# A change to a kernel

A Trainium2 kernel in raw Bass. Each change is traced through the code before it is run; then its result is given, and at the end why.

## The inputs

From the reference program:

~~~python
D_MODEL = 2048
BATCH = 1
SEQ = 256
DEPTH = 1
CHUNK = 64
HEAD_DIM = 128
N_MIX_HEADS = D_MODEL // HEAD_DIM
SB_HEADS = N_MIX_HEADS // 2
RET_HEADS = N_MIX_HEADS - SB_HEADS
SB_WIDTH = SB_HEADS * HEAD_DIM
RET_WIDTH = RET_HEADS * HEAD_DIM
MIX_WIDTH = SB_WIDTH + RET_WIDTH
IN_WIDTH = 3 * SB_WIDTH + 4 * RET_WIDTH
Q_BLOCK = 128
ROPE_THETA = 10000.0
PEER_HEADS = 8
PEER_KEYS = 128
PEER_EXPERTS = PEER_KEYS * PEER_KEYS
PEER_KEY_DIM = 256
PEER_HALF = PEER_KEY_DIM // 2
PEER_TOPK = 16
PEER_TOKEN_BLOCK = 128
LN_EPS = 1e-5
NORM_EPS = 1e-6
DEEPNORM_ALPHA = (2.0 * DEPTH) ** 0.25
DEEPNORM_BETA = (8.0 * DEPTH) ** -0.25
kernel_name = 'hybrid_sb_retention_peer_block'
_drawn_inputs = setup_inputs
def setup_inputs(seed: int = 0) -> dict:
    key = jax.random.key(seed)
    ks = jax.random.split(key, 14)
    f32 = jnp.float32
    def nrm(k, shape, scale):
        return scale * jax.random.normal(k, shape, f32)
    return {
        'x': jax.random.normal(ks[0], (BATCH, SEQ, D_MODEL), f32),
        'w_in': nrm(ks[1], (DEPTH, D_MODEL, IN_WIDTH), D_MODEL ** -0.5),
        'sb_norm_w': 1.0 + nrm(ks[2], (DEPTH, SB_WIDTH), 0.02),
        'ret_norm_w': 1.0 + nrm(ks[3], (DEPTH, RET_WIDTH), 0.02),
        'w_out': nrm(ks[4], (DEPTH, MIX_WIDTH, D_MODEL), DEEPNORM_BETA * MIX_WIDTH ** -0.5),
        'ln1_w': 1.0 + nrm(ks[5], (DEPTH, D_MODEL), 0.02),
        'ln1_b': nrm(ks[6], (DEPTH, D_MODEL), 0.02),
        'w_pq': nrm(ks[7], (DEPTH, D_MODEL, PEER_HEADS * PEER_KEY_DIM), D_MODEL ** -0.5),
        'sub_keys': nrm(ks[8], (DEPTH, PEER_HEADS, 2, PEER_KEYS, PEER_HALF), PEER_HALF ** -0.5),
        'expert_u': nrm(ks[9], (DEPTH, PEER_EXPERTS, D_MODEL), D_MODEL ** -0.5),
        'expert_v': nrm(ks[10], (DEPTH, PEER_EXPERTS, D_MODEL), DEEPNORM_BETA),
        'ln2_w': 1.0 + nrm(ks[11], (DEPTH, D_MODEL), 0.02),
        'ln2_b': nrm(ks[12], (DEPTH, D_MODEL), 0.02),
    }
def setup_inputs(seed=0):
    import zlib
    import numpy as np
    out = dict(_drawn_inputs(seed))
    spreads = {}
    factors = {'ret_norm_w': 3.145, 'ln2_w': 8.46, 'ln2_b': 8.457, 'sb_norm_w': 2.842}
    for name, (base, spread) in spreads.items():
        noise = np.random.default_rng([zlib.crc32(name.encode()), seed]).standard_normal(out[name].shape)
        drawn = base * np.exp(spread * noise) if base else spread * noise
        out[name] = __import__('jax').numpy.asarray(drawn.astype(out[name].dtype))
    for name, factor in factors.items():
        out[name] = (out[name] * factor).astype(out[name].dtype)
    return out
~~~

## The kernel

This version passes the check below. Parts that the changes do not touch are left out, as marked.

~~~python
from contextlib import ExitStack
import numpy as np
import concourse.bass as bass
from concourse import mybir
P = 128
SEQ, D = 256, 2048
TB = SEQ // P
KT = D // P
HD = 128
SBH, RTH = 8, 8
INW = 3 * SBH * HD + 4 * RTH * HD
CHUNK = 64
# ... lines 13 to 16 left out
COLS = 512
ALPHA = 2.0 ** 0.25
LN_EPS, NORM_EPS = 1e-5, 1e-6
# ... lines 20 to 22 left out
G_IN, G_OUT, G_PQ = INW // COLS, D // COLS, D // COLS
Q_OUT = G_IN * KT
Q_PQ = Q_OUT + G_OUT * KT
Q_U = Q_PQ + G_PQ * KT
Q_V = Q_U + NT * 4
RAWS, SPLITS = 4, 4
# ... lines 29 to 39 left out
HALF = KT // 2
ROWS = 4
DMA1, DMA4 = 16, 16 * ROWS
F_X, F_MIX, F_X1, F_Q = 0, 8, 16, 24
def layer_kernel(nc, x, w_in, sb_norm_w, ret_norm_w, w_out, ln1_w, ln1_b, w_pq, sub_keys,
# ... lines 45 to 48 left out
    with ctx:
        base = 16512
        def at(name, shape, dt, offset):
            return nc.alloc_sbuf_tensor_at(name, [P, *shape], dt, offset=offset)
        A_HI, A_LO = base, base + 16384
        RAW, SPL = base + 32768, base + 49152
        KEEP = base + 65536
        W0 = 98272
        act_hi = at("act_hi", [KT, SEQ], f32r, A_HI)
        act_lo = at("act_lo", [KT, SEQ], f32r, A_LO)
        raw = at("raw", [RAWS, 2, COLS], f32, RAW)
        split_hi = at("split_hi", [SPLITS, COLS], f32r, SPL)
        split_lo = at("split_lo", [SPLITS, COLS], f32r, SPL + 8192)
        small = at("small", [2, P], f32, KEEP)
        picks_t = at("picks_t", [3, SEQ], f32, KEEP + 1024)
        stats = at("stats", [256], f32, KEEP + 4096)
        moments = at("moments", [TB, RTH, 2], f32, W0 + 127616)
# ... lines 66 to 71 left out
        wexp = at("wexp", [NT, SEQ], f32, W0)
        proj = at("proj", [TB, INW], f32, W0)
        x_nat = at("x_nat", [TB, D], f32, W0 + 57344)
        mixed = at("mixed", [TB, D], f32, W0 + 73728)
        x1_cols = at("x1_cols", [TB, D], f32, W0 + 73728)
        cst = at("cst", [4608], f32, W0 + 90112)
        norm_w = at("norm_w", [D], f32, W0 + 108544)
        qk_t = at("qk_t", [2, 2, SEQ], f32, W0 + 116736)
        z_sb = at("z_sb", [384], f32, W0 + 120832)
        soft_l = at("soft_l", [384], f32, W0 + 122368)
        soft_p = at("soft_p", [384], f32, W0 + 123904)
        stage = at("stage", [2, TB, HD], f32, W0 + 125440)
        scales = at("scales", [2], f32, W0 + 127488)
        bn_sb = at("bn_sb", [TB, SBH * 6], f32, W0 + 127744)
# ... lines 86 to 91 stand in the diff
        keys_t = at("keys_t", [SETS, PKEYS], f32, W0 + 49152)
        keys_nat = at("keys_nat", [SETS, HD], f32, W0 + 90112)
        scores = at("scores", [TB, SETS, PKEYS], f32, W0 + 98304)
        T0 = W0 + 114688
        idx_f = at("idx_f", [TB * PH, 2, TOPK], f32, T0 + 2048)
        best = at("best", [TB * PH, TOPK], f32, T0 + 4096)
        pos_u = at("pos_u", [TB * PH, TOPK], u32, T0 + 5120)
        pos_f = at("pos_f", [2, TB * PH, TOPK], f32, T0 + 6144)
        pos_i = at("pos_i", [2, TB * PH, TOPK], u32, T0 + 8192)
# ... lines 101 to 105 left out
        head_s = at("head_s", [2, 2, PKEYS], f32, W0 + 90112)
        head_i = at("head_i", [2, 2, TOPK], u32, W0 + 92160)
        head_b = at("head_b", [2, TOPK], f32, W0 + 92416)
        head_p = at("head_p", [2, TOPK], u32, W0 + 92544)
# ... lines 110 to 112 left out
        y_out = at("y_out", [TB, D], f32, W0)
        ps = ctx.enter_context(nc.psum_tensor("ps", [P, 8, COLS], f32))
        x1_dram = nc.dram_tensor("x1_dram", (P, TB, D), f32, kind="Internal").ap()
# ... lines 116 to 123 left out
        def sem(name):
            return ctx.enter_context(nc.semaphore(name))
        raw_ready = [sem(f"raw_ready{i}") for i in range(RAWS)]
        hi_ready = sem("hi_ready")
        lo_ready = sem("lo_ready")
        split_free = sem("split_free")
        acc_free = sem("acc_free")
# ... lines 131 to 138 left out
        rot_ready = sem("rot_ready")
        scales_ready, staged, qk_out = sem("scales_ready"), sem("staged"), sem("qk_out")
        soft_abs, soft_exp, soft_max, gate_weighted = (
            sem(n) for n in ("soft_abs", "soft_exp", "soft_max", "gate_weighted"))
        keys_turned, keys_out = sem("keys_turned"), sem("keys_out")
        qk_turned, q_out, k_out = sem("qk_turned"), sem("q_out"), sem("k_out")
        z_ready, c_ready, o_ready, o_out = sem("z_ready"), sem("c_ready"), sem("o_ready"), sem("o_out")
        z_masked, soft_ready, spm_ready, la_ready, a_ready = (
# ... lines 147 to 153 stand in the diff
        picks_turned, picks_ready = sem("picks_turned"), sem("picks_ready")
        dist_ready, hot_ready, weighted, gate_ready, gates_free = (
            sem(n) for n in ("dist_ready", "hot_ready", "weighted", "gate_ready", "gates_free"))
        ranked, set_staged, set_kept = sem("ranked"), sem("set_staged"), sem("set_kept")
        ones_ready, late_used = sem("ones_ready"), sem("late_used")
        abs_ready, carried = sem("abs_ready"), sem("carried")
# ... lines 160 to 166 stand in the diff
        y_ready = sem("y_ready")
        v_chain, a_chain, g_chain = sem("v_chain"), sem("a_chain"), sem("g_chain")
        MEAN, VAR, RSTD, NHALF, SHIFT, BN = 0, 16, 48, 80, 112, 160
        class Chain:
            def __init__(self, eng, s):
                self.eng, self.sem, self.n = eng, s, 0
            def step(self, instruction):
                self.n += 1
                instruction.then_inc(self.sem, 1)
                self.eng.wait_ge(self.sem, self.n)
            def add(self, instruction):
                self.n += 1
                instruction.then_inc(self.sem, 1)
# ... lines 180 to 190 left out
        PQ_RAW = Q_PQ // 8 * DMA1
        U_RAW = PQ_RAW + (Q_U - Q_PQ) // 8 * DMA4
# ... lines 193 to 197 left out
        def _(sp):
            def dense(view, first_q, g, wait):
                for kk in range(KT // 2):
                    if wait or kk >= RAWS:
                        sp.wait_ge(lo_ready, g * KT + first_q + 2 * kk + 2 - 2 * RAWS)
                    sp.dma_start(raw[:, kk % RAWS, :, :], view[:, 2 * kk:2 * kk + 2, bass.ds(g * COLS, COLS)]
                                 ).then_inc(raw_ready[kk % RAWS], 16)
            def out_pair(pair):
                for n in range(4 * HALF // 2):
                    kind, g, k = n // HALF, n % HALF // (HALF // 2), n % (HALF // 2)
                    sp.wait_ge(lo_ready, Q_OUT + pair * 4 * HALF + 2 * n + 2 - 2 * RAWS)
                    sp.dma_start(raw[:, n % RAWS, :, :],
                                 w_out_v[:, kind * HALF + 2 * k:kind * HALF + 2 * k + 2,
                                         (2 * pair + g) * COLS:(2 * pair + g + 1) * COLS]
                                 ).then_inc(raw_ready[n % RAWS], 16)
            def by_rows(g, wait):
                for kk in range(KT // 2):
                    if wait or kk >= RAWS:
                        sp.wait_ge(lo_ready, g * KT + Q_PQ + 2 * kk + 2 - 2 * RAWS)
                    c = 2 * kk % 8
                    for r in range(ROWS):
                        sp.dma_start(raw[32 * r:32 * r + 32, kk % RAWS, :, :],
                                     w_pq_v[kk // 4, r, :, c:c + 2, bass.ds(g * COLS, COLS)]
                                     ).then_inc(raw_ready[kk % RAWS], 16)
            def u_half(i, k):
                j = i * 2 + k // 2
                for r in range(ROWS):
                    sp.dma_start(raw[32 * r:32 * r + 32, k, :, :].rearrange("p a (b d) -> p (a b) d", b=2),
                                 u_rows[k % 2, r, :, bass.ds(j * 4, 4), :]).then_inc(raw_ready[k], 16)
# ... lines 227 to 230 left out
            def v_half(j, hf, slot):
                sp.dma_start(raw[:, slot, :, :].rearrange("p a b -> p (a b)"),
                             v_v[bass.ds(j * P, P), hf * 1024:hf * 1024 + 1024]).then_inc(raw_ready[slot], 16)
# ... lines 234 to 253 left out
            sp.wait_ge(x1_ready, 3)
# ... lines 255 to 258 left out
            for k in range(RAWS):
                sp.wait_ge(lo_ready, Q_U - 2 * RAWS + 2 * k + 2)
# ... lines 261 to 266 left out
            def v_pairs(first, end):
                with sp.Fori(first, end) as i:
                    for n in range(RAWS):
                        sp.wait_ge(lo_ready, i * 8 + (Q_V + 2 * n + 2 - 2 * RAWS))
                        v_half(i * 2 + n // 2, n % 2, n)
            v_pairs(1, 3)
            sp.wait_ge(split_free, Q_V + SPLITS)
# ... lines 274 to 291 left out
        def _(pe):
            pe.sem_inc(split_free, SPLITS)
            def turn(fill, sources):
                if fill >= 4:
                    pe.wait_ge(turn_done, fill - 3)
                for i, s in enumerate(sources):
                    last = nc.tensor.transpose(ps[:, 4 + fill % 4, i * P:(i + 1) * P], s, ident)
                last.then_inc(turned, 1)
            def three(acc, l_hi, l_lo, r_hi, r_lo, first, last):
                nc.tensor.matmul(acc, l_hi, r_hi, start=first, stop=False)
                nc.tensor.matmul(acc, l_hi, r_lo, start=False, stop=False)
                return nc.tensor.matmul(acc, l_lo, r_hi, start=False, stop=last)
            def dense(g, parity, after=None):
                pe.wait_ge(acc_free, g + 1)
                for k in range(KT):
                    pe.wait_ge(lo_ready, g * KT + (k + 1))
                    for b in range(TB):
                        c = slice(b * P, (b + 1) * P)
                        last = three(ps[:, 2 * parity + b, :], act_hi[:, k, c], act_lo[:, k, c],
                                     split_hi[:, k % SPLITS, :], split_lo[:, k % SPLITS, :], k == 0, k == KT - 1)
                    last.then_inc(split_free, 1)
# ... lines 313 to 324 left out
            def sb_head(it):
                def after(k):
                    if k == AT_TURN:
                        pe.wait_ge(staged, it + 1)
                        pe.wait_ge(qk_out, it)
                        for n in range(4):
                            last = nc.tensor.transpose(ps[:, 4, n * P:(n + 1) * P], stage[:, n // 2, n % 2, :], ident)
                        last.then_inc(qk_turned, 1)
# ... lines 333 to 358 left out
            pe.wait_ge(acc_free, G_IN + 2)
            pe.wait_ge(rot_ready, 2 * TB)
            def rt_cols(it, kind):
                first = (3 * SBH + kind * RTH + it) * HD
# ... lines 363 to 367 left out
            def turn_qk(it):
# ... lines 369 to 371 left out
                for n in range(4):
                    last = nc.tensor.transpose(ps[:, banks(it)[0], n * P:(n + 1) * P],
                                               proj[:, n % 2, rt_cols(it, n // 2)], ident)
                last.then_inc(qk_turned, 1)
# ... lines 376 to 395 left out
                    turn_qk(s)
                if 0 <= s - 1 < RT_FIRST:
                    z_product(s - 1)
                if 0 <= s - 2 < RT_FIRST:
                    values(s - 2)
            def turn_mixed(kind):
                for f in range(4):
                    b, col = f // 2, (kind * HALF + f % 2 * 4) * P
# ... lines 404 to 411 stand in the diff
                        k, n = kind * HALF + kk, s * HALF + kk
                        pe.wait_ge(lo_ready, Q_OUT + (2 * pair + kind) * 2 * HALF + n + 1)
                        for b in range(TB):
                            c = slice(b * P, (b + 1) * P)
                            last = three(ps[:, 2 * s + b, :], act_hi[:, k, c], act_lo[:, k, c],
                                         split_hi[:, n % SPLITS, :], split_lo[:, n % SPLITS, :], k == 0, k == KT - 1)
                        last.then_inc(split_free, 1)
                        if after:
                            after(n)
# ... lines 421 to 425 left out
                    z_product(it - 1)
                if it < RTH:
                    turn_qk(it)
            pe.wait_ge(q_out, RT_FIRST)
            pe.wait_ge(k_out, RT_FIRST)
            pe.wait_ge(a_ready, SBH + RT_FIRST)
            pe.wait_ge(o_out, SBH + RT_FIRST)
            turn_mixed(0)
# ... lines 434 to 441 stand in the diff
                    last = nc.tensor.transpose(ps[:, 4 + f, i * P:(i + 1) * P], keys_nat[:, 4 * f + i, :], ident)
                last.then_inc(keys_turned, 1)
            pe.wait_ge(keys_out, 4)
            def turn_x1(f):
                if f % 2 == 0:
                    pe.wait_ge(x1_ready, f // 2 + 1) if f < 6 else pe.wait_ge(x1_last, 1)
                b, k = fill_place(f)
                turn(F_X1 + f, [x1_cols[:, b, (k + i) * P:(k + i + 1) * P] for i in range(4)])
            def second_half(k):
                if k < 4:
                    turn_x1(4 + k)
                if k == HALF - 1:
                    pe.wait_ge(turn_done, F_X1 + 8)
            for f in range(4):
                turn_x1(f)
            pe.wait_ge(turn_done, F_X1 + 4)
            first = G_IN + G_OUT
            dense(first, 0, second_half)
            dense(first + 1, 1)
            with pe.Fori(1, G_PQ // 2) as i:
                for s in range(2):
                    dense(i * 2 + (first + s), s)
            pe.wait_ge(acc_free, G_IN + G_OUT + G_PQ + 2)
# ... lines 465 to 467 left out
            for f in range(8):
                if f >= 2:
                    pe.wait_ge(sc_out, f - 1)
                for i in range(4):
                    s, b = f % 4 * 4 + i, f // 4
                    last = nc.tensor.matmul(ps[:, 2 + f % 2, i * P:(i + 1) * P], q_t[:, s, b * P:(b + 1) * P],
                                            keys_t[:, s, :], start=True, stop=True)
                last.then_inc(sc_ready, 1)
            def score_pair(pair, after=None):
                for q in range(8):
                    if q % 4 == 0:
                        pe.wait_ge(score_free, pair * 2 + (q // 4 + 1))
                    pe.wait_ge(lo_ready, pair * 8 + (Q_U + q + 1))
                    for i in range(4):
                        last = three(ps[:, q // 4, 0:SEQ], split_hi[:, q % SPLITS, i * P:(i + 1) * P],
                                     split_lo[:, q % SPLITS, i * P:(i + 1) * P], act_hi[:, q % 4 * 4 + i, :],
                                     act_lo[:, q % 4 * 4 + i, :], q % 4 == 0 and i == 0, q % 4 == 3 and i == 3)
                    last.then_inc(split_free, 1)
                    if after:
                        after(q)
            def picks_after(q):
                if q == 5:
                    pe.wait_ge(topk_done, 1)
                    for a, bank, col in ((0, 2, 0), (1, 3, 0), (2, 2, SEQ)):
                        for b in range(TB):
                            last = nc.tensor.transpose(ps[:, bank, col + b * P:col + (b + 1) * P],
                                                       pick_n[:, a, b, :], ident)
                    last.then_inc(picks_turned, 1)
            def gates_after(n0):
                def after(q):
                    if q % 4 == 1:
# ... lines 499 to 501 left out
                        for i in range(4):
                            last = nc.tensor.matmul(ps[:, 2 + parity, i * P:(i + 1) * P], hot[:, parity, 1, i, :],
                                                    hot[:, parity, 0, i, :], start=True, stop=True)
                        last.then_inc(gate_ready, 1)
# ... lines 506 to 515 left out
            def value_tile(n0, t, first, last_tile):
                pe.wait_ge(w_lo, (n0 // 4 + t + 1) if isinstance(n0, int) else n0 // 4 + (t + 1))
                for q in range(4 * t, 4 * t + 4):
                    if first and q < 2:
                        pe.wait_ge(score_free, NT + q + 1)
                    pe.wait_ge(lo_ready, n0 + (Q_V + q + 1))
                    for b in range(TB):
                        c = slice(b * P, (b + 1) * P)
                        last = three(ps[:, b * 4 + q % 4, :], whalf_hi[:, t, c], whalf_lo[:, t, c],
                                     split_hi[:, q % SPLITS, :], split_lo[:, q % SPLITS, :], first, last_tile)
                    last.then_inc(split_free, 1)
# ... lines 527 to 535 left out
            pe.wait_ge(lo_ready, Q_V + NT * 4)
            for b in range(TB):
                c = slice(b * P, (b + 1) * P)
                for q in range(4):
                    last = three(ps[:, b * 4 + q, :], whalf_hi[:, 1, c], whalf_lo[:, 1, c], split_hi[:, q, :],
                                 split_lo[:, q, :], False, True)
                last.then_inc(values_ready, 1)
        @block.scalar
        def _(act):
            chain = Chain(act, a_chain)
            act.sem_inc(acc_free, 2)
            act.sem_inc(score_free, 2)
            def split(n, q, values=False, by_rows=False):
                if q % 2 == 0 and by_rows:
                    act.wait_ge(raw_ready[q // 2], PQ_RAW + (n - Q_PQ) // 8 * DMA4 + DMA4)
                elif q % 2 == 0:
                    start = (V_RAW - Q_V * DMA1 // 8) if values else 0
                    act.wait_ge(raw_ready[q // 2], n * (DMA1 // 8) + (start + DMA1))
                act.wait_ge(split_free, n + (q + 1))
                nc.scalar.activation(split_hi[:, q % SPLITS, :], raw[:, q // 2, q % 2, :], ACT.Copy
                                     ).then_inc(hi_ready, 1)
# ... lines 557 to 564 left out
            def mixed_hi(kind):
                for f in range(4):
                    act.wait_ge(turned, F_MIX + 4 * kind + f + 1)
# ... lines 568 to 571 left out
            def turned_hi(first, begin=0, end=8):
                for f in range(first + begin, first + end):
                    act.wait_ge(turned, f + 1)
                    fb, k = fill_place(f - first)
                    nc.scalar.activation(act_hi[:, k:k + 4, fb * P:(fb + 1) * P],
                                         ps[:, 4 + f % 4, :].rearrange("p (k t) -> p k t", k=4), ACT.Copy
                                         ).then_inc(turn_hi, 1)
# ... lines 579 to 581 left out
            def to_proj(g, parity):
                act.wait_ge(split_free, g * KT + (KT + SPLITS))
                nc.scalar.activation(proj[:, :, bass.ds(g * COLS, COLS)], ps[:, 2 * parity:2 * parity + 2, :],
                                     ACT.Copy).then_inc(acc_free, 1)
# ... lines 586 to 588 left out
            def sb_head(it):
                def after(q):
# ... lines 591 to 619 left out
            act.wait_ge(acc_free, G_IN + 2)
            def queries_out(it):
# ... lines 622 to 624 left out
                nc.scalar.activation(qk_t[:, it % 2, 0, :], ps[:, bank, 0:256], ACT.Copy).then_inc(q_out, 1)
            def result_out(it):
                act.wait_ge(o_ready, SBH + it + 1)
                bank = it % 2 * 4 + 3 if it < RT_FIRST else 7
                nc.scalar.activation(mixed[:, :, (SBH + it) * HD:(SBH + it + 1) * HD],
                                     ps[:, bank, 0:256].rearrange("p (b d) -> p b d", b=TB), ACT.Copy
                                     ).then_inc(o_out, 1)
            gate_cols = slice(INW - RTH * HD, INW)
# ... lines 633 to 637 left out
                if 0 <= s - 2 < RT_FIRST:
                    result_out(s - 2)
            mixed_hi(0)
            for n in range(4, 20):
                split(Q_OUT + n // 8 * 8, n % 8)
                it = RT_FIRST + n - 4
                if it < RTH:
                    queries_out(it)
                if RT_FIRST <= it - 2 < RTH:
# ... lines 647 to 653 stand in the diff
                                     ACT.Copy).then_inc(keys_out, 1)
            def scale_last(n, buf):
                act.wait_ge(shift_ready, n + 1)
                part = x_piece(buf, 3)
                nc.scalar.activation(part, part, ACT.Identity, scale=stats[:, RSTD + TB - 1:RSTD + TB],
                                     bias=stats[:, SHIFT:SHIFT + 1]).then_inc(last_scaled, 1)
            scale_last(0, x_nat)
            turned_hi(F_X1, 0, 4)
            def second_half(q):
                if q < 8:
                    turned_hi(F_X1, q, q + 1)
            def to_q(g, parity):
                n = g - G_IN - G_OUT
                act.wait_ge(split_free, g * KT + KT + SPLITS)
                nc.scalar.activation(q_nat[:, :, n * COLS:(n + 1) * COLS], ps[:, 2 * parity:2 * parity + 2, :],
                                     ACT.Copy).then_inc(acc_free, 1)
            for g in range(G_IN + G_OUT, G_IN + G_OUT + G_PQ - 1):
                dense_group(g, g % 2, to_q, second_half if g == G_IN + G_OUT else None, True)
            g = G_IN + G_OUT + G_PQ - 1
            for q in range(4, 16):
                split(g * KT + q // 8 * 8, q % 8, by_rows=True)
            to_q(g, g % 2)
            def split_u(pair, q, part_a):
                act.wait_ge(dve_turned, turned_at(q // 2, pair))
                act.wait_ge(split_free, pair * 8 + (Q_U + q + 1))
                src = u_cols[:, q // 2, q % 2, :] if part_a else ps[:, 4 + q % 4, :]
                nc.scalar.activation(split_hi[:, q % SPLITS, :], src, ACT.Copy).then_inc(hi_ready, 1)
            def gelu(pair, t, is_late):
                act.wait_ge(split_free, pair * 8 + (Q_U + SPLITS + 4 * t + 4))
# ... lines 683 to 700 left out
            def keep_set(n, s):
# ... lines 702 to 705 left out
                nc.scalar.activation(pos_u[:, bass.ds(n, 1), :].rearrange("p a k -> p (a k)"), head_p[:, s, :],
                                     ACT.Copy).then_inc(set_kept, 1)
# ... lines 708 to 724 left out
            act.sem_inc(late_used, 2)
            act.sem_inc(set_kept, 2)
            for f in range(8):
                act.wait_ge(sc_ready, f + 1)
                nc.scalar.activation(scores[:, f // 4, f % 4 * 4:f % 4 * 4 + 4, :].rearrange("p s k -> p (s k)"),
                                     ps[:, 2 + f % 2, :], ACT.Copy).then_inc(sc_out, 1)
# ... lines 731 to 758 left out
            def split_w(n, t, static=False):
                act.wait_ge(split_free, n + (Q_V + SPLITS + 4 * t - 4) if static or t > 0 else n + (Q_V + SPLITS - 4))
# ... lines 761 to 784 left out
        def _(dve):
            chain = Chain(dve, v_chain)
            vec = nc.vector
            def split(n, q):
                dve.wait_ge(hi_ready, n + (q + 1))
                vec.tensor_tensor(split_lo[:, q % SPLITS, :], raw[:, q // 2, q % 2, :],
                                  split_hi[:, q % SPLITS, :].bitcast(f32), ALU.subtract).then_inc(lo_ready, 1)
# ... lines 792 to 796 left out
            def turned_lo(first, order, begin=0, end=8):
                for f in range(first + begin, first + end):
                    dve.wait_ge(turn_hi, order * 8 + f - first + 1)
                    fb, k = fill_place(f - first)
                    vec.tensor_tensor(act_lo[:, k:k + 4, fb * P:(fb + 1) * P],
                                      ps[:, 4 + f % 4, :].rearrange("p (k t) -> p k t", k=4),
                                      act_hi[:, k:k + 4, fb * P:(fb + 1) * P].bitcast(f32), ALU.subtract
                                      ).then_inc(turn_done, 1)
# ... lines 805 to 809 left out
            def sb_head(it):
                def after(q):
                    if q == AT_Z + 4:
                        dve.wait_ge(soft_abs, it + 1)
                        vec.tensor_tensor(z_sb[:, :], ps[:, 5, 0:384], masked, ALU.subtract).then_inc(z_masked, 1)
                    if q == AT_Z + 7:
# ... lines 816 to 818 left out
                        vec.scalar_tensor_tensor(out=soft_p[:, :], in0=z_sb[:, :], scalar=0.0, in1=soft_l[:, :],
                                                 op0=ALU.max, op1=ALU.add).then_inc(soft_max, 1)
                        dve.wait_ge(soft_max, it + 1)
                        vec.tensor_tensor(soft_p[:, :], soft_p[:, :], causal, ALU.mult).then_inc(spm_ready, 1)
                    if q == AT_SUMS + 4:
                        dve.wait_ge(c_ready, it + 1)
                        vec.tensor_tensor(soft_p[:, :], z_sb[:, :], ps[:, 6, 0:384], ALU.subtract).then_inc(la_ready, 1)
# ... lines 826 to 834 left out
            dve.wait_ge(acc_free, G_IN + 2)
# ... lines 836 to 852 left out
            def sb_variances():
# ... lines 854 to 857 left out
                dve.wait_ge(v_chain, chain.n)
# ... lines 859 to 861 left out
                vec.scalar_tensor_tensor(out=own, in0=own, scalar=NORM_EPS, in1=var, op0=ALU.add, op1=ALU.add
                                         ).then_inc(var_ready, 1)
            def sb_norm(b):
                dve.wait_ge(rstd_ready, 1)
# ... lines 866 to 868 left out
                vec.tensor_tensor(mixed[:, b, sb], mixed[:, b, sb], norm_w[:, sb], ALU.mult).then_inc(sb_ready, 1)
# ... lines 870 to 887 left out
            def head_variances():
                dve.wait_ge(v_chain, chain.n)
                for it in range(RT_FIRST, RTH):
                    head_moments(it)
                dve.wait_ge(v_chain, chain.n)
                vec.tensor_scalar(stats[:, VAR:VAR + TB * RTH].rearrange("p (b h) -> p b h", b=TB),
                                  moments[:, :, :, 1], NORM_EPS, None, ALU.add).then_inc(var_ready, 1)
            NORM_STEPS = TB * 5
            def norm_step(step):
                b, part = step // 5, step % 5
                if part < 4:
                    if step == 0:
                        dve.wait_ge(rstd_ready, 2)
# ... lines 901 to 905 left out
                else:
                    dve.wait_ge(v_chain, chain.n)
                    dve.wait_ge(gate_weighted, TB)
                    ret = slice(SBH * HD, D)
                    vec.tensor_tensor(mixed[:, b, ret], mixed[:, b, ret], proj[:, b, INW - RTH * HD:INW], ALU.mult
                                      ).then_inc(mixed_ready, 1)
            def mixed_lo(kind):
                for f in range(4):
                    dve.wait_ge(turn_hi, HALF + 4 * kind + f + 1)
                    k = kind * HALF + f % 2 * 4
                    part = act_hi[:, k:k + 4, f // 2 * P:(f // 2 + 1) * P]
                    vec.tensor_tensor(act_lo[:, k:k + 4, f // 2 * P:(f // 2 + 1) * P],
                                      ps[:, 4 + f, :].rearrange("p (k t) -> p k t", k=4), part.bitcast(f32),
                                      ALU.subtract).then_inc(turn_done, 1)
            mixed_lo(0)
            dve.wait_ge(v_chain, chain.n)
            for it in range(RT_FIRST):
                head_moments(it)
            for n in range(4, 20):
                split(Q_OUT + n // 8 * 8, n % 8)
# ... lines 926 to 928 left out
                if RT_FIRST <= it - 1 < RTH:
                    decayed(it - 1)
                if RT_FIRST <= it - 3 < RTH:
                    head_stats(it - 3)
                if it == RTH + 3:
                    head_variances()
                if it > RTH + 3 and it - RTH - 4 < NORM_STEPS:
                    norm_step(it - RTH - 4)
# ... lines 937 to 968 stand in the diff
                chain.step(vec.scalar_tensor_tensor(out=part, in0=part, scalar=stats[:, MEAN + 2 * blk:MEAN + 2 * blk + 1],
                                                    in1=w[:, cols], op0=ALU.subtract, op1=ALU.mult))
                if turned_cols:
                    for r in range(ROWS):
                        some = slice(256 * r, 256 * r + 256)
                        last = vec.scalar_tensor_tensor(out=strided(x_piece(x1_cols, n))[:, r, :, :],
                                                        in0=part[:, some].rearrange(runs, c=8),
                                                        scalar=stats[:, RSTD + blk:RSTD + blk + 1],
                                                        in1=b_[:, cols][:, some].rearrange(runs, c=8),
                                                        op0=ALU.mult, op1=ALU.add)
# ... lines 979 to 990 stand in the diff
                    turned_lo(F_X1, 2, q, q + 1)
            dense_group(G_IN + G_OUT, second_half)
            with dve.Fori(1, G_PQ - 1) as i:
                dense_group(i + (G_IN + G_OUT))
            g = G_IN + G_OUT + G_PQ - 1
            for q in range(4, 16):
                split(g * KT + q // 8 * 8, q % 8)
            for f in range(8):
# ... lines 999 to 1001 left out
            def split_u(pair, q):
                dve.wait_ge(hi_ready, pair * 8 + (Q_U + q + 1))
                vec.tensor_tensor(split_lo[:, q % SPLITS, :], ps[:, 4 + q % 4, :],
                                  split_hi[:, q % SPLITS, :].bitcast(f32), ALU.subtract).then_inc(lo_ready, 1)
            def turn_u(pair, k, part_a=False):
                dve.wait_ge(raw_ready[k], pair * DMA4 + (U_RAW + DMA4))
                if part_a:
                    if not (isinstance(pair, int) and pair == 0):
                        dve.wait_ge(lo_ready, pair * 8 + (Q_U + 2 * k - 6))
                    dst = u_cols[:, k, :, :]
                else:
                    if not (isinstance(pair, int) and pair == PAIRS_A and k < 2):
                        dve.wait_ge(lo_ready, pair * 8 + (Q_U + 2 * k - 2))
                    dst = ps[:, 4 + k % 2 * 2:6 + k % 2 * 2, :]
                vec.transpose(dst.rearrange("p a (c g i) -> p g (a c) i", g=4, i=32),
                              raw[:, k, :, :].rearrange("p a (b c q) -> p (a b) c q", b=2, c=8)
# ... lines 1018 to 1023 left out
            class LoopChain:
                def __init__(self, i, first, steps):
                    self.i, self.first, self.steps, self.n = i, first, steps, 0
                def add(self, instruction):
                    self.n += 1
                    instruction.then_inc(v_chain, 1)
                    return self.n
                def until(self, n):
                    dve.wait_ge(v_chain, self.i * self.steps + (self.first + n))
                    dve.sem_inc(carried, 1)
# ... lines 1034 to 1040 left out
            def rank_set(lc, n, s):
# ... lines 1042 to 1045 left out
                dve.sem_inc(carried, 1)
                dve.wait_ge(set_kept, n + 1)
                dve.sem_inc(carried, 1)
# ... lines 1049 to 1066 left out
                first = lc.add(vec.max(head_b[:, s, 0:8], pairs))
# ... lines 1068 to 1082 left out
            def late_tile(pair, t):
                dve.wait_ge(score_free, pair * 2 + (t + 3))
                row = wexp[:, bass.ds(pair * 2 + t, 1), :].rearrange("p a t -> p (a t)")
                vec.tensor_tensor(row, row, late[:, t % 2, :], ALU.mult).then_inc(late_used, 1)
            def apply_gates(n, parity):
                dve.wait_ge(gate_ready, n + 1)
                part = wexp[:, :, bass.ds(n * 4, 4)]
# ... lines 1090 to 1092 left out
            def u_pair(pair, groups=None, between=None):
                for k in (2, 3):
                    split_turn(pair, k)
                    if k == 2:
                        if groups is not None:
                            dve.wait_ge(gates_free, groups + 2)
# ... lines 1099 to 1101 left out
                for k in (4, 5):
                    split_turn(pair, k)
                    if k == 4:
                        if groups is not None:
                            dve.wait_ge(gates_free, groups + 3)
# ... lines 1107 to 1111 left out
            def softmax_start():
                dve.wait_ge(set_kept, SOFT + 2)
                chain.step(vec.tensor_copy(gsum[:, 0, :], best[:, :, 0]))
                vec.tensor_tensor(best[:, :, :], best[:, :, :], gsum[:, 0, :].unsqueeze(2)
                                  .to_broadcast([P, TB * PH, TOPK]), ALU.subtract).then_inc(best_ready, 1)
# ... lines 1117 to 1164 left out
            dve.wait_ge(lo_ready, Q_U + 8 * PAIRS_A)
# ... lines 1166 to 1169 left out
            def picks_out():
# ... lines 1171 to 1174 left out
                dve.sem_inc(gates_free, 2)
# ... lines 1176 to 1187 left out
            def split_w(n, t):
                dve.wait_ge(w_hi, (n // 4 + t + 1) if isinstance(n, int) else n // 4 + (t + 1))
                vec.tensor_tensor(whalf_lo[:, t % 2, :], wexp[:, bass.ds(n // 4 + t, 1), :].rearrange("p a t -> p (a t)"),
                                  whalf_hi[:, t % 2, :].bitcast(f32), ALU.subtract).then_inc(w_lo, 1)
# ... lines 1192 to 1218 left out
            dve.wait_ge(v_chain, chain.n)
# ... lines 1220 to 1223 left out
        def _(pool):
            chain = Chain(pool, g_chain)
            eng = nc.gpsimd
            eng.memset(stats[:, NHALF:NHALF + 32], -0.5).then_inc(halfexp, 1)
            eng.memset(scales[:, 0:1], SCALE).then_inc(scales_ready, 1)
            eng.memset(scales[:, 1:2], 1.0).then_inc(scales_ready, 1)
# ... lines 1230 to 1236 left out
            def rotary(kind):
                first_col = (3 * SBH + kind * RTH) * HD
                half = HD // 2
                for b in range(TB):
# ... lines 1241 to 1245 left out
                    chain.step(eng.tensor_tensor(rot[:, 0, :, :], xs,
                                                 cos_t[:, b:b + 1, :].to_broadcast([P, RTH, HD]), ALU.mult))
                    eng.tensor_tensor(xs, rot[:, 0, :, :], rot[:, 1, :, :], ALU.add).then_inc(rot_ready, 1)
                    pool.wait_ge(rot_ready, TB * kind + b + 1)
            pool.wait_ge(scales_ready, 2)
            pool.wait_ge(acc_free, SB_GROUP + 2)
# ... lines 1252 to 1254 left out
            q_groups, k_groups = ((3 * SBH + n * RTH) * HD // COLS for n in (1, 2))
            pool.wait_ge(acc_free, q_groups + 2)
# ... lines 1257 to 1259 left out
            pool.wait_ge(acc_free, k_groups + 2)
# ... lines 1261 to 1263 left out
            def norm_last(n, buf, w, b_, done):
                pool.wait_ge(last_scaled, n + 1)
                part, cols = x_piece(buf, 3), slice(1024, D)
                chain.step(eng.tensor_tensor(part, part, w[:, cols], ALU.mult))
                if n == 0:
                    runs = "p (r c q) -> p r c q"
                    eng.tensor_tensor(strided(x_piece(x1_cols, 3)), part.rearrange(runs, r=ROWS, c=8),
                                      b_[:, cols].rearrange(runs, r=ROWS, c=8), ALU.add).then_inc(done, 1)
# ... lines 1272 to 1281 stand in the diff
                    pool.wait_ge(norms_in, 32)
                    for b in range(TB):
# ... lines 1284 to 1290 stand in the diff
                        eng.tensor_tensor(split_lo[:, q % SPLITS, :], u_cols[:, q // 2, q % 2, :],
                                          split_hi[:, q % SPLITS, :].bitcast(f32), ALU.subtract).then_inc(lo_ready, 1)
                    for q in range(8):
                        split_lo_u(0, q)
                    pool.wait_ge(x1_out, 16)
                    pool.wait_ge(sc_ready, 8)
                    free_rows, kept_rows = 56, 88
                    eng.memset(wexp[:, LATE:free_rows, :], 1.0).then_inc(ones_ready, 1)
                    with pool.Fori(1, PAIRS_A) as i:
                        for q in range(8):
                            split_lo_u(i, q)
                    pool.wait_ge(lo_ready, Q_U + 8 * PAIRS_A)
                    eng.memset(wexp[:, free_rows:kept_rows, :], 1.0)
                    pool.wait_ge(topk_done, 1)
                    eng.memset(wexp[:, kept_rows:NT, :], 1.0).then_inc(ones_ready, 1)
                    pool.wait_ge(picks_ready, 1)
                    def distances(n, parity, wait):
                        if wait:
                            pool.wait_ge(gate_ready, n - 1)
                        eng.tensor_tensor(hot[:, parity, :, :, :],
                                          iota.unsqueeze(1).unsqueeze(1).to_broadcast([P, 2, 4, P]),
                                          picks_t[:, 0:2, bass.ds(n * 4, 4)].unsqueeze(3).to_broadcast([P, 2, 4, P]),
                                          ALU.subtract).then_inc(dist_ready, 1)
                    def weigh(n, parity):
                        pool.wait_ge(hot_ready, n + 1)
                        rows = hot[:, parity, 1, :, :]
                        eng.tensor_tensor(rows, rows, picks_t[:, 2, bass.ds(n * 4, 4)].unsqueeze(2)
                                          .to_broadcast([P, 4, P]), ALU.mult).then_inc(weighted, 1)
# ... lines 1319 to 1362 left out
~~~

## The check

Each version is built for the chip and then run in the instruction-level simulator with its race detector on. The run must end, and the outputs must be finite and agree with the reference within bounds. A version can fail by a data race, a semaphore race, a deadlock, NaN or inf, wrong values, a read of memory that it has not written, or a refusal by the build. The simulator fills memory that was never written with NaN and refuses most reads of bytes that still belong to an earlier tile.

## Change 1, to the kernel above

~~~diff
--- before.py
+++ after.py
@@ -86,6 +86,8 @@
         moments_sb = at("moments_sb", [TB, SBH, 2], f32, W0 + 128128)
         ln_w = at("ln_w", [D], f32, W0)
         ln_b = at("ln_b", [D], f32, W0 + 8192)
+        held_hi = at("held_hi", [HALF, COLS], f32r, W0 + 16384)
+        held_lo = at("held_lo", [HALF, COLS], f32r, W0 + 32768)
         q_nat = at("q_nat", [TB, D], f32, W0 + 16384)
         q_t = at("q_t", [KT, SEQ], f32, W0 + 32768)
         u_cols = at("u_cols", [RAWS, 2, COLS], f32, W0 + 57344)
@@ -147,7 +149,7 @@
             sem(n) for n in ("z_masked", "soft_ready", "spm_ready", "la_ready", "a_ready"))
         gated = sem("gated")
         sb_ready, mixed_ready = sem("sb_ready"), sem("mixed_ready")
-        x1_ready = sem("x1_ready")
+        x1_ready, out_done = sem("x1_ready"), sem("out_done")
         var_ready, rstd_ready = sem("var_ready"), sem("rstd_ready")
         sc_ready, sc_out = sem("sc_ready"), sem("sc_out")
         best_ready, exp_ready, topk_done = sem("best_ready"), sem("exp_ready"), sem("topk_done")
@@ -160,7 +162,6 @@
         w_hi, w_lo = sem("w_hi"), sem("w_lo")
         halfexp = sem("halfexp")
         sb_bn_ready = sem("sb_bn_ready")
-        bn_ready = sem("bn_ready")
         values_ready = sem("values_ready")
         shift_ready, last_scaled = sem("shift_ready"), sem("last_scaled")
         x1_last, y_last = sem("x1_last"), sem("y_last")
@@ -404,8 +405,8 @@
                     pe.wait_ge(sb_ready, b + 1) if kind == 0 else pe.wait_ge(mixed_ready, b + 1)
                     turn(F_MIX + 4 * kind + f, [mixed[:, b, col + i * P:col + (i + 1) * P] for i in range(4)])
                 pe.wait_ge(turn_done, F_MIX + 4 * kind + 4)
-            def out_half(pair, kind, after=None):
-                for s in range(2):
+            def out_half(pair, kind, after=None, groups=2):
+                for s in range(groups):
                     if kind == 0:
                         pe.wait_ge(acc_free, G_IN + 2 * pair + s + 1)
                     for kk in range(HALF):
@@ -434,8 +435,20 @@
             out_half(0, 0, last_heads)
             turn_mixed(1)
             out_half(0, 1)
-            for kind in range(2):
-                out_half(1, kind)
+            out_half(1, 0)
+            out_half(1, 1, groups=1)
+            for b in range(TB):
+                for kk in range(HALF):
+                    n = 3 * HALF + kk
+                    if b == 0:
+                        pe.wait_ge(lo_ready, Q_OUT + 4 * HALF + n + 1)
+                    c = slice(b * P, (b + 1) * P)
+                    last = three(ps[:, 2 + b, :], act_hi[:, HALF + kk, c], act_lo[:, HALF + kk, c],
+                                 held_hi[:, kk, :], held_lo[:, kk, :], False, kk == HALF - 1)
+                    if kk < HALF - 1 and b == 0:
+                        last.then_inc(split_free, 1)
+                last.then_inc(out_done, 1)
+            pe.sem_inc(split_free, 1)
             pe.wait_ge(keys_in, 16)
             for f in range(4):
                 for i in range(4):
@@ -647,7 +660,13 @@
                     result_out(it - 2)
             mixed_hi(1)
             for n in range(20, G_OUT * KT + 4):
-                split(Q_OUT + n // 8 * 8, n % 8, by_rows=n >= G_OUT * KT)
+                if n // HALF == G_OUT * 2 - 1:
+                    if n % 2 == 0:
+                        act.wait_ge(raw_ready[n % 8 // 2], (Q_OUT + n) // 8 * DMA1 + DMA1)
+                    nc.scalar.activation(held_hi[:, n % HALF, :], raw[:, n % 8 // 2, n % 2, :], ACT.Copy
+                                         ).then_inc(hi_ready, 1)
+                else:
+                    split(Q_OUT + n // 8 * 8, n % 8, by_rows=n >= G_OUT * KT)
             for f in range(4):
                 act.wait_ge(keys_turned, f + 1)
                 nc.scalar.activation(keys_t[:, 4 * f:4 * f + 4, :].rearrange("p s k -> p (s k)"), ps[:, 4 + f, :],
@@ -937,32 +956,50 @@
             for step in range(20 - 4 + RT_FIRST - RTH - 4, NORM_STEPS):
                 norm_step(step)
             mixed_lo(1)
-            def residual(g):
-                dve.wait_ge(split_free, Q_OUT + g // 2 * 4 * HALF + (3 + g % 2) * HALF + SPLITS)
-                s, part = g % 2, x_nat[:, :, g * COLS:(g + 1) * COLS]
-                vec.scalar_tensor_tensor(out=part, in0=part, scalar=ALPHA, in1=ps[:, 2 * s:2 * s + 2, :],
-                                         op0=ALU.mult, op1=ALU.add).then_inc(acc_free, 1)
-                dve.wait_ge(acc_free, G_IN + g + 3)
-                for b in range(TB):
+            def residual(g, blocks=range(TB)):
+                b0, b1 = blocks[0], blocks[-1] + 1
+                if len(blocks) == TB:
+                    dve.wait_ge(split_free, Q_OUT + g // 2 * 4 * HALF + (3 + g % 2) * HALF + SPLITS)
+                else:
+                    dve.wait_ge(out_done, b1)
+                s, part = g % 2, x_nat[:, b0:b1, g * COLS:(g + 1) * COLS]
+                chain.step(vec.scalar_tensor_tensor(out=part, in0=part, scalar=ALPHA, in1=ps[:, 2 * s + b0:2 * s + b1, :],
+                                                    op0=ALU.mult, op1=ALU.add))
+                if b1 == TB:
+                    dve.sem_inc(acc_free, 1)
+                for b in blocks:
                     at_g = BN + 24 * b + 6 * g
-                    vec.bn_stats(stats[:, at_g:at_g + 6], x_nat[:, b, g * COLS:(g + 1) * COLS]).then_inc(bn_ready, 1)
+                    chain.add(vec.bn_stats(stats[:, at_g:at_g + 6], x_nat[:, b, g * COLS:(g + 1) * COLS]))
             for n in range(20, G_OUT * KT + 4):
-                split(Q_OUT + n // 8 * 8, n % 8)
-                if n % 32 == 27:
+                if n // HALF == G_OUT * 2 - 1:
+                    dve.wait_ge(hi_ready, Q_OUT + n + 1)
+                    vec.tensor_tensor(held_lo[:, n % HALF, :], raw[:, n % 8 // 2, n % 2, :],
+                                      held_hi[:, n % HALF, :].bitcast(f32), ALU.subtract).then_inc(lo_ready, 1)
+                else:
+                    split(Q_OUT + n // 8 * 8, n % 8)
+                if n % 32 == 27 and n < 56:
                     residual(n // 32 * 2)
-                if n % 32 == 3:
+                if n % 32 == 3 and n < 64:
                     residual(n // 32 * 2 - 1)
+            residual(G_OUT - 2)
+            def block_var(b):
+                dve.wait_ge(v_chain, chain.n)
+                chain.step(vec.bn_aggr(stats[:, MEAN + 2 * b:MEAN + 2 * b + 2], stats[:, BN + 24 * b:BN + 24 * b + 24]))
+                vec.tensor_scalar(stats[:, VAR + b:VAR + b + 1], stats[:, MEAN + 2 * b + 1:MEAN + 2 * b + 2], LN_EPS, None,
+                                  ALU.add).then_inc(var_ready, 1)
+            def last_shift():
+                last = MEAN + 2 * (TB - 1)
+                vec.scalar_tensor_tensor(out=stats[:, SHIFT:SHIFT + 1], in0=stats[:, last:last + 1], scalar=-1.0,
+                                         in1=stats[:, RSTD + TB - 1:RSTD + TB], op0=ALU.mult, op1=ALU.mult
+                                         ).then_inc(shift_ready, 1)
             def row_stats(n):
                 for b in range(TB):
                     chain.add(vec.bn_aggr(stats[:, MEAN + 2 * b:MEAN + 2 * b + 2], stats[:, BN + 24 * b:BN + 24 * b + 24]))
                 dve.wait_ge(v_chain, chain.n)
                 vec.tensor_scalar(stats[:, VAR:VAR + TB], stats[:, MEAN + 1:MEAN + 2 * TB:2], LN_EPS, None, ALU.add
                                   ).then_inc(var_ready, 1)
-                dve.wait_ge(rstd_ready, n + 3)
-                last = MEAN + 2 * (TB - 1)
-                vec.scalar_tensor_tensor(out=stats[:, SHIFT:SHIFT + 1], in0=stats[:, last:last + 1], scalar=-1.0,
-                                         in1=stats[:, RSTD + TB - 1:RSTD + TB], op0=ALU.mult, op1=ALU.mult
-                                         ).then_inc(shift_ready, 1)
+                dve.wait_ge(rstd_ready, n + 4)
+                last_shift()
             def norm_piece(buf, w, b_, n, turned_cols=False):
                 blk, cols, part = n % 2, slice(n // 2 * 1024, n // 2 * 1024 + 1024), x_piece(buf, n)
                 runs = "p (c q) -> p c q"
@@ -979,12 +1016,18 @@
                     return last
                 return vec.scalar_tensor_tensor(out=part, in0=part, scalar=stats[:, RSTD + blk:RSTD + blk + 1],
                                                 in1=b_[:, cols], op0=ALU.mult, op1=ALU.add)
-            dve.wait_ge(bn_ready, G_OUT * TB)
             dve.wait_ge(ln1_in, 32)
-            row_stats(0)
+            residual(G_OUT - 1, (0,))
+            block_var(0)
+            dve.wait_ge(rstd_ready, 3)
             norm_piece(x_nat, ln_w, ln_b, 0, True).then_inc(x1_ready, 1)
+            residual(G_OUT - 1, (1,))
+            block_var(1)
+            turned_lo(F_X1, 2, 0, 2)
+            dve.wait_ge(rstd_ready, 4)
+            last_shift()
             norm_piece(x_nat, ln_w, ln_b, 1, True).then_inc(x1_ready, 1)
-            turned_lo(F_X1, 2, 0, 4)
+            turned_lo(F_X1, 2, 2, 4)
             norm_piece(x_nat, ln_w, ln_b, 2, True).then_inc(x1_ready, 1)
             def second_half(q):
                 if q < 8:
@@ -1272,10 +1315,10 @@
                 else:
                     eng.tensor_tensor(part, part, b_[:, cols], ALU.add).then_inc(done, 1)
             pool.wait_ge(halfexp, 1)
-            for n in range(4):
+            for n in range(5):
                 pool.wait_ge(var_ready, n + 1)
-                w = 16 if n < 2 else TB
-                eng.tensor_tensor(stats[:, RSTD:RSTD + w], stats[:, VAR:VAR + w],
+                first, w = ((0, 16), (0, 16), (0, 1), (1, 1), (0, TB))[n]
+                eng.tensor_tensor(stats[:, RSTD + first:RSTD + first + w], stats[:, VAR + first:VAR + first + w],
                                   stats[:, NHALF:NHALF + w], ALU.pow).then_inc(rstd_ready, 1)
                 if n == 0:
                     pool.wait_ge(gated, 1)
@@ -1284,7 +1327,7 @@
                         cols = slice(INW - RTH * HD, INW)
                         eng.tensor_tensor(proj[:, b, cols], proj[:, b, cols], norm_w[:, SBH * HD:D], ALU.mult
                                           ).then_inc(gate_weighted, 1)
-                if n == 2:
+                if n == 3:
                     norm_last(0, x_nat, ln_w, ln_b, x1_last)
                     def split_lo_u(pair, q):
                         pool.wait_ge(hi_ready, pair * 8 + (Q_U + q + 1))
~~~

### Trace

1. The diff, in order.
- New buffers `held_hi` (W0+16384 to W0+32768) and `held_lo` (W0+32768 to W0+49152).
- New semaphore `out_done`; `bn_ready` is removed.
- PE: `out_half` takes `groups`. The last half-group (group 3, kind 1) runs block by block from the held buffers into banks 2 and 3, with `out_done` per block, 7 increments of `split_free` and one `pe.sem_inc(split_free, 1)`.
- ACT and DVE: splits n = 56..63 go to the held buffers.
- DVE: `residual` takes `blocks` and uses `chain`; `block_var` and `last_shift` are new; `row_stats` waits for `n + 4`; the LN1 section is reordered, with `turned_lo(F_X1, 2, 0, 2)` placed earlier.
- Pool: five power rounds instead of four; the large body moves to n == 3.

2. Held buffers: what was there before? `proj` is [2, 7168] f32 at W0, so block 0 covers bytes 0 to 28672 and block 1 covers 28672 to 57344. `held_hi` therefore lies over the block 0 gate columns (24576 to 28672). Their last reader is DVE's part 4 of `norm_step`, which increments `mixed_ready`. PE's `turn_mixed(1)` waits for that, and ACT's `mixed_hi(1)` waits for `turned`, ahead of n = 56. The PE reads of `proj` precede `turn_mixed(1)` in PE's order, where matmuls complete in program order. `held_lo` is written after `hi_ready`. Later, `q_nat` takes the `held_hi` bytes; `to_q` first waits for `split_free` from dense matmuls behind the held ones. No unordered access appears here.

3. Held data: who writes it before PE reads? For kk = 0, PE waits `lo_ready >= Q_OUT + 32 + 24 + 1`, the 57th output split, n = 56. For kk = 7 it waits for the 64th. Block 1 rereads the same data. Row index n % 8 equals kk. Raw slot n % 8 // 2 and its count `(Q_OUT + n) // 8 * 16 + 16` agree with what `split` would wait for. Closed.

4. PSUM: group 3 has s = 1, so banks 2 and 3. Kind 0 opened both accumulations in `out_half(1, 0)`. DVE reads bank 2 after `out_done` 1 while PE writes bank 3, which are different banks. `x_nat[:, b0:b1, ...]` and `ps[:, 2:3, :]` both have shape [128, 1, 512]. Closed.

5. `split_free` totals: the old second group gave 8; the new code gives 7 + 1 = 8. For n = 64..67, ACT waits for Q_OUT + 65 to Q_OUT + 68, and the last of these needs the bare `sem_inc`. Can that increment come early? The Trainium skill's PSUM page says a sequencer instruction waits only for dispatch, not completion, of earlier engine work. The bare increment has no completion wait before it, so it might count ahead of a matmul. The nearest sensitive wait is `residual(2)`: Q_OUT + 32 + 24 + 4 = Q_OUT + 60, the end of group 2, which lies 48 matmuls before the `sem_inc`. This is a possible fault, dependent on how far dispatch runs ahead; it stays open as a risk.

6. `acc_free`: `dve.sem_inc(acc_free, 1)` follows `chain.step`, which waits for completion. It runs once for each of groups 0 to 3, the last with block 1. PE's `dense(18)` needs 19 = 2 + 14 + 3, which is groups 0 to 2; `dense(19)` needs 20, which is group 3. Counts agree.

7. Statistics: `var_ready` is 1 (stick-breaking heads), 2 (retention heads), 3 and 4 (blocks), then 5 from the final `row_stats`. Pool's rounds at n = 2 and n = 3 use (0, 1) and (1, 1), writing RSTD+0 and RSTD+1. DVE waits for `rstd_ready` 3, then 4; `row_stats(1)` waits for 5. `block_var` waits for every `v_chain` step, so `bn_stats` has landed before `bn_aggr`. `bn_ready` went together with its wait. Closed.

8. The new LN1 order on DVE:
   - `residual(G_OUT - 1, (0,))`, `block_var(0)`, wait `rstd_ready` 3, `norm_piece(... 0, True)`, giving `x1_ready` 1;
   - `residual(G_OUT - 1, (1,))`, `block_var(1)`;
   - `turned_lo(F_X1, 2, 0, 2)`;
   - `dve.wait_ge(rstd_ready, 4)`, `last_shift()`, which gives `shift_ready` 1.

   For f = 24 the third item waits `turn_hi >= 2 * 8 + 0 + 1 = 17`. Who gives the 17th? The x fills give 8. The mixed fills give the next 8, as `mixed_lo` shows by waiting for `HALF + 4 * kind + f + 1`, that is 9 to 16. The 17th can only come from ACT's `turned_hi(F_X1, 0, 4)`.

9. Does ACT reach that call? Its printed, unchanged order after the key copies is `scale_last(0, x_nat)` and then `turned_hi(F_X1, 0, 4)`. `scale_last` begins with `act.wait_ge(shift_ready, n + 1)`, so `shift_ready >= 1`. The increment comes from `last_shift`, formerly the tail of `row_stats`. On DVE, `last_shift()` now stands behind `turned_lo(F_X1, 2, 0, 2)`.

   Can something else break the circle? PE can do its part: `turn_x1(0)` and `turn_x1(1)` need `x1_ready` 1, which `norm_piece` 0 supplied, so `turned` reaches 26. ACT is not there to evacuate these banks, because it is held on `shift_ready`. Pool completes round n = 3 from `var_ready` 4, and its `norm_last` then waits for `last_scaled`, which `scale_last` would give. Neither PE nor Pool increments `shift_ready`.

   The circle is: DVE waits for `turn_hi` 17 from ACT, and ACT waits for `shift_ready` 1 from DVE. In the code before, `row_stats(0)` issued the shift ahead of every `turned_lo(F_X1, ...)`, so no circle existed.

10. Weighing: the circle in step 9 is met on every schedule, with both in-order streams stopped in LN1. The bare `sem_inc` in step 5 is earlier in program order but is only a possible race. Buffers, banks and the other counts close. The forecast is a deadlock between ACT's `scale_last(0, x_nat)` and DVE's `turned_lo(F_X1, 2, 0, 2)`.

Verdict before the run: it deadlocks (chance of passing: 3 in 100).

### Result

The version failed with a semaphore race.

~~~text
SemaphoreRace: PE (I-2384) increments semaphore 106:split_free from 291 to 292 and is not ordered after Activation (I-4624)'s wait for it >= 289, which can be met by PE (I-2306) (incremented it to 281), PE (I-2313) (incremented it to 282), PE (I-2320) (incremented it to 283), PE (I-2327) (incremented it to 284), PE (I-2331) (incremented it to 285), PE (I-2335) (incremented it to 286), PE (I-2339) (incremented it to 287), PE (I-2343) (incremented it to 288), PE (I-2347) (incremented it to 289) and also by PE (I-2306) (incremented it to 281), PE (I-2313) (incremented it to 282), PE (I-2320) (incremented it to 283), PE (I-2327) (incremented it to 284), PE (I-2331) (incremented it to 285), PE (I-2335) (incremented it to 286), PE (I-2339) (incremented it to 287), PE (I-2343) (incremented it to 288) and this update: on hardware the wait may pass after either.
~~~

## Trying a fix

Step 5 found it: I-2384 is the bare `pe.sem_inc(split_free, 1)`, 291 to 292, against ACT's wait for 289 (`Q_OUT + 65`). A block 1 matmul must carry this count, ordered behind I-2347. Step 9's separate circle needs ACT's first two fills ahead of `scale_last`.

~~~diff
--- before.py
+++ after.py
@@ -446,8 +446,7 @@
                     last = three(ps[:, 2 + b, :], act_hi[:, HALF + kk, c], act_lo[:, HALF + kk, c],
                                  held_hi[:, kk, :], held_lo[:, kk, :], False, kk == HALF - 1)
-                    if kk < HALF - 1 and b == 0:
+                    if (kk < HALF - 1 and b == 0) or (kk == 0 and b == 1):
                         last.then_inc(split_free, 1)
                 last.then_inc(out_done, 1)
-            pe.sem_inc(split_free, 1)
             pe.wait_ge(keys_in, 16)
             for f in range(4):
@@ -677,6 +676,7 @@
                 nc.scalar.activation(part, part, ACT.Identity, scale=stats[:, RSTD + TB - 1:RSTD + TB],
                                      bias=stats[:, SHIFT:SHIFT + 1]).then_inc(last_scaled, 1)
+            turned_hi(F_X1, 0, 2)
             scale_last(0, x_nat)
-            turned_hi(F_X1, 0, 4)
+            turned_hi(F_X1, 2, 4)
             def second_half(q):
                 if q < 8:
~~~

The total stays eight, and the eighth increment now completes behind the other matmuls. It frees a `split_hi` slot last read at n = 55, so coming before the end of block 1 is harmless. ACT's fills 0 and 1 need only `x1_ready` 1, which precedes DVE's `turned_lo`; `turn_hi` 17 and 18 then let `last_shift` run. The main remaining risk is an ordering in left-out lines around LN1 or the statistics. Chance of passing: 86 in 100.

The patched version passed the check.

The run confirms that the two edits together pass; no run tested either alone, and the patched version was not run on a chip. The race is cured and nothing of the change is given up, though `scale_last` now stands behind two fills. "behind the other matmuls" is false: seven kk steps of block 1 follow. "must carry" and "needs" overstate: by the code, a PE wait for `out_done` 2 ahead of the bare increment would also order it, and DVE's wait for `rstd_ready` 4 with `last_shift()` ahead of `turned_lo` would also open the circle (neither was run).

## Why change 1 failed

The rule is the one the message applies: an increment that a wait did not count, but that can stand in for one that it counted, must be ordered after the wait or after the increments that it counted. The Trainium skill's PSUM page gives the missing order: a sequencer instruction waits only for dispatch. Before the change, `out_half` attached all eight increments to matmuls, which complete in program order.

On a chip the early count is possible, but by the code's arithmetic harmless here: `split_hi` slots 0 to 3 were last read by n = 52 to 55, released at 281 to 284, and one early increment still leaves at least 288 real ones (not run).

The trace in hindsight. Step 5 found the line and the mechanism, listed the waits Q_OUT + 65 to Q_OUT + 68, then tested the wrong one. It called `residual(2)` the nearest sensitive wait, yet DVE reaches that only after `hi_ready` for n = 67, behind ACT's wait for 292. Testing the first listed wait against seven matmul increments plus a bare one would have shown two ways to meet it.

Step 10 then called this "only a possible race" and ranked the deadlock above it. That assumed timing decides; the detector objects to missing order, and this increment comes before LN1 is reached.

The circle in steps 8 and 9 does stand in the printed code. No run showed it, since the race was reported first. The patched version puts `turned_hi(F_X1, 0, 2)` ahead of `scale_last` and so lacks it. Two figures in those steps are false: `F_X1` is 16, so step 8's fill is f = 16, not 24, and in step 9 `turned` reaches 18, not 26; the count of 17 and the circle hold all the same.

To carry over. When a change replaces an increment on a matmul by a bare `sem_inc` on the same semaphore, test every wait whose count the earlier matmul increments are meant to meet: if the bare one can stand in for one of them, the checker reports it, even where the data would survive and a certain deadlock lies later.
